# A change to a kernel

A Trainium2 kernel in raw Bass. Each change is traced through the code before it is run; then its result is given, and at the end why.

## The inputs

From the reference program:

~~~python
D_MODEL = 1024
BATCH = 1
SEQ = 256
DEPTH = 2
HEAD_DIM = 64
N_BRANCH = 4
BRANCH_WIDTH = D_MODEL // N_BRANCH
POOL_WINDOWS = (2, 4, 8, 16)
N_POOL_GROUPS = len(POOL_WINDOWS)
POOL_GROUP = BRANCH_WIDTH // N_POOL_GROUPS
CONV_K = 3
MOBA_HEADS = BRANCH_WIDTH // HEAD_DIM
MOBA_BLOCK = 256
MOBA_TOPK = 3
MOBA_Q_CHUNK = 64
FOX_HEADS = BRANCH_WIDTH // HEAD_DIM
FOX_Q_BLOCK = 128
D_FF = 4 * D_MODEL
ROPE_THETA = 500000.0
ROPE_DIM = HEAD_DIM // 4
ALPHA = (2 * DEPTH) ** 0.25
BETA = (8 * DEPTH) ** -0.25
LN_EPS = 1e-5
FORGET_BIAS_INIT = 2.0
IN_SPLIT_WIDTHS = (BRANCH_WIDTH,) * 10 + (FOX_HEADS, N_BRANCH * D_MODEL)
IN_WIDTH = 10 * BRANCH_WIDTH + FOX_HEADS + N_BRANCH * D_MODEL
FORGET_COL0 = 10 * BRANCH_WIDTH
GRID_W = 64
CTX_LEN = 256
DIFF_HEADS = 4
DIFF_V_DIM = 2 * HEAD_DIM
WIN_Q_HEADS = 8
WIN_KV_HEADS = 2
WINDOW = 128
WIN_BLOCK = 128
Q_BLOCK = 128
ROPE_BASE = 10000.0
DIFF_QK_W = DIFF_HEADS * 2 * HEAD_DIM
DIFF_VW = DIFF_HEADS * DIFF_V_DIM
N_GROUPS = 4
def setup_inputs(seed=0):
    out = dict(first_inputs(seed))
    for name, value in second_inputs(seed + 1).items():
        if name != "x":
            out[name + "_2"] = value
    return out
def setup_inputs(seed=0):
    import zlib
    import numpy as np
    out = dict(_drawn_inputs(seed))
    spreads = {}
    factors = {'pool_scale': 6.766,
     'b_up': 6.095,
     'ctx_2': 2.795,
     'attn_lambda_2': 45.306,
     'attn_subln_g_2': 35.561,
     'attn_sink_2': 8.0,
     'hy_conv_b_2': 8.0,
     'hy_ffn_b_2': 6.314,
     'hy_sin_freq_2': 8.0,
     'mod_b_2': 2.842}
    for name, (base, spread) in spreads.items():
        noise = np.random.default_rng([zlib.crc32(name.encode()), seed]).standard_normal(out[name].shape)
        drawn = base * np.exp(spread * noise) if base else spread * noise
        out[name] = jnp.asarray(drawn.astype(out[name].dtype))
    for name, factor in factors.items():
        out[name] = (out[name] * factor).astype(out[name].dtype)
    return out
~~~

## The kernel

This version passes the check below. Parts that the changes do not touch are left out, as marked.

~~~python
import math
from contextlib import ExitStack
import numpy as np
import concourse.bass as bass
from concourse import mybir
F32 = mybir.dt.float32
I32 = mybir.dt.int32
ALU = mybir.AluOpType
ACT = mybir.ActivationFunctionType
AX = mybir.AxisListType
P = 128
D = 1024
N = 256
TT = N // P
KC = D // P
# ... lines 16 to 26 left out
CAP = 64
# ... lines 28 to 110 left out
    for L in range(4):
# ... lines 112 to 116 left out
MOD_STEPS = modulation_steps()
FIRST_STEPS = 4
DOWN_BOTH = 5
def mod_slots():
    at, out = FIRST_STEPS, {}
    for l in range(2):
        beside = [("in", l, j) for j in range(13) if l or j >= 5] + [("up", l, j) for j in range(8)] \
            + [("dn", l, j) for j in range(7)]
        for key in beside:
# ... lines 126 to 130 left out
MOD_SLOTS = mod_slots()
def plan_pieces():
    out = []
    def step(key):
        if key in MOD_SLOTS:
            L, j, which = MOD_STEPS[MOD_SLOTS[key]]
# ... lines 137 to 166 left out
    for i, key in enumerate(out):
# ... lines 168 to 175 left out
def build(nc, a, out):
    pieces, place = plan_pieces()
    ctx = ExitStack()
    with ctx:
        def sb(name, shape, dt=F32):
            return ctx.enter_context(nc.sbuf_tensor(name, shape, dt))
        def sem(name):
            return ctx.enter_context(nc.semaphore(name))
        ring = sb("ring", [P, SLOTS, RING])
        small = sb("small", [P, SMALL_W])
        const = sb("const", [P, CONST_W])
        X = sb("X", [P, TT, D])
        XN = sb("XN", [P, TT, D])
        UT = sb("UT", [P, KC, N])
        lnrow = sb("lnrow", [P, 2, D])
        grow = sb("grow", [P, D])
        diag = sb("diag", [P, D])
        acc = sb("acc", [P, 2, 512])
        trig = sb("trig", [P, 2, N])
        modc = sb("modc", [P, 4, 48])
# ... lines 196 to 201 stand in the diff
        std = sb("std", [P, TT])
        rstd = sb("rstd", [P, TT])
        smax = sb("smax", [P, 64])
        ssum = sb("ssum", [P, 64])
        ssink = sb("ssink", [P, 64])
        lam = sb("lam", [P, 8])
        ART = 11008
        arena = sb("arena", [P, ART])
        banks = ctx.enter_context(nc.psum_tensor("banks", [P, BANKS + 2, 512], F32))
        def view(at, *dims):
            n = math.prod(dims)
            assert at + n <= ART, (at, dims)
            v = arena[:, at:at + n]
            if len(dims) == 2:
                v = v.rearrange("p (a b) -> p a b", b=dims[1])
            if len(dims) == 3:
                v = v.rearrange("p (a b c) -> p a b c", b=dims[1], c=dims[2])
            return v
        def S(name, i=0, n=None):
            o, w = SMALL[name]
            return small[:, o + i:o + (w if n is None else i + n)]
        def C(name, i=0, n=None):
            o, w = CONST[name]
            return const[:, o + i:o + (w if n is None else i + n)]
        posi = view(0, N).bitcast(I32)
        share = view(1024, 2, 512)
        XW = view(0, TT, D)
        PR = view(0, 16, N)
        VV = view(4096, 2, TT, N)
        Y = view(5120, 8, N)
        SM1, P1, PT1 = view(7168, 2, 256), view(7680, 4, 256), view(8704, 2, 256)
# ... lines 233 to 239 stand in the diff
        ftmp = view(9216, 2, 512)
        QK = view(0, 15, N)
        KX = view(3840, 6, N)
        VC = view(5376, 4, 640)
        HC = view(7936, KC, N)
# ... lines 245 to 249 left out
        KR = view(6144, TT, D)
        KI = lnrow
        SY = view(8192, TT, D)
# ... lines 253 to 283 left out
        acc_ready = sem("ada_sum_ready")
        merged_ready = sem("merged_ready")
# ... lines 286 to 291 left out
        softplus_ready = sem("softplus_ready")
        cum_ready = sem("forget_cumsum_ready")
        rope_ready = sem("rope_ready")
        pool_ready = sem("pool_ready")
        conv_ready = sem("conv_ready")
# ... lines 297 to 299 left out
        gate_ready = sem("gate_ready")
# ... lines 301 to 324 left out
        for L in (2, 3):
# ... lines 326 to 337 left out
        def piece(eng, key):
            s, use = place[key]
            eng.wait_ge(slot_full[s], 16 * use)
            return ring[:, s, :]
        def take(pe, name, hold=None):
            if hold is None:
                b = group_n[0] % BANKS
                group_n[0] += 1
            else:
                b = BANKS + hold
            if group_uses[b]:
                pe.wait_ge(evicted[b], group_uses[b])
            group_uses[b] += 1
            group_of[name] = (b, group_uses[b])
            return banks[:, b, :]
        def finish(ins, name):
            ins.then_inc(full[group_of[name][0]], 1)
        def filled(eng, name):
            b, use = group_of[name]
            eng.wait_ge(full[b], use)
            return banks[:, b, :]
        def emptied(ins, name):
            ins.then_inc(evicted[group_of[name][0]], 1)
        def wait_evicted(eng, name):
            b, use = group_of[name]
            eng.wait_ge(evicted[b], use)
        def release(key, name):
            b, use = group_of[name]
            released[key] = (full[b], use)
# ... lines 367 to 374 left out
        def units(L):
            us = []
            if L < 2:
                for m in range(2):
                    qc, kc = (8, 10) if m == 0 else (12, 14)
                    for h in range(4):
                        b = (h % 2) * HD
                        for i in range(TT):
# ... lines 383 to 389 stand in the diff
            else:
                for h in range(4):
                    for i in range(TT):
                        for m in range(2):
                            b = m * HD
                            us.append(dict(
                                name=(L, 0, h, i, m), nk=512, q=QK[b:b + HD, h, i * P:i * P + P],
                                keys=[(0, QK[b:b + HD, 8 + h, :]), (N, KX[b:b + HD, h, :])], fox=False, h=h, i=i,
                                mask=None, sink=None, pair=m,
# ... lines 399 to 401 left out
                for h in range(8):
                    b, g = (h % 2) * HD, h // 4
                    kc, kx = (12, 4) if g == h % 2 else (13, 5)
                    for i in range(TT):
                        us.append(dict(
                            name=(L, 1, h, i), nk=512, q=QK[b:b + HD, 4 + h // 2, i * P:i * P + P],
                            keys=[(0, QK[b:b + HD, kc, :]), (N, KX[b:b + HD, kx, :])], fox=False, h=h, i=i,
                            mask=C("wmask", 512 * i, 512), sink=sinkb[:, h:h + 1], pair=None,
# ... lines 410 to 428 left out
        def numbered(L):
            us = units(L)
            turn = 0
            for n, u in enumerate(us):
                u["n"] = n
                u["turn"] = turn
                if u["pair"] != 0:
                    turn += 1
            return us
        OUT_SRC = {0: MT, 1: MT, 2: None, 3: U}
# ... lines 439 to 445 left out
        def _(pe):
            pe.wait_ge(loaded, 16 * NPRO)
            def mm(o, lhs, rhs, start, stop):
                return nc.tensor.matmul(o, lhs, rhs, start=start, stop=stop)
            summed = [0]
            def modulation(until):
                for n in range(summed[0], until):
                    L, j, which = MOD_STEPS[n]
                    g = ("ada", L, j, which)
                    bank = take(pe, g, n % 2)
                    pe.wait_ge(acc_ready, n + 1)
                    for q in range(4):
                        x = mm(bank[:, q:q + 1], acc[:, n % 2, q * P:q * P + P], C("ones", 0, 1), True, True)
                    finish(x, g)
                    released[("ada", L, j)] = (acc_ready, n + 1)
                    summed[0] = n + 1
            def beside(*key):
                if key in MOD_SLOTS:
                    modulation(MOD_SLOTS[key])
            def gate_rows(L, i):
                for h in range(2):
                    g = ("rows", L, i, h)
                    bank = take(pe, g, h)
                    pe.wait_ge(diag_ready, 2 * L + i + 1)
                    finish(mm(bank, C("ones"), diag[:, h * 512:h * 512 + 512], True, True), g)
            def turn(name, src, ready=None, count=0):
                groups = [(take(pe, (name, c2)), c2) for c2 in range(KC // 2)]
                for t in range(TT):
                    if ready is not None:
                        pe.wait_ge(ready, count + t + 1)
                    for bank, c2 in groups:
                        for c in range(2):
                            x = nc.tensor.transpose(bank[:, c * N + t * P:c * N + t * P + P],
                                                    src[:, t, (2 * c2 + c) * P:(2 * c2 + c + 1) * P], C("ident"))
# ... lines 480 to 507 left out
            def first_pieces(name, kind, l, src, ready, count):
                groups = [(kind, l, j, q) for j in range(2) for q in range(2)]
                held = []
                for i, g in enumerate(groups):
                    if i == 3:
                        turn_tile(name, src, 1, ready, count)
                    held.append(take(pe, g))
                    pair_tile(held[i], name, wview((kind, l, g[2])), g[3] * N, 0)
                for bank, g in zip(held, groups):
                    finish(pair_tile(bank, name, wview((kind, l, g[2])), g[3] * N, 1), g)
                    if g[3]:
                        release((kind, l, g[2]), g)
                        beside(kind, l, g[2])
            def two_values(g, w, col, src):
                bank = take(pe, g)
                for t in range(TT):
                    for k in range(KC):
                        x = mm(bank[:, t * N:t * N + N], src[:, k, t * P:t * P + P], w[:, k, col:col + N],
                               k == 0, k == KC - 1)
# ... lines 527 to 533 stand in the diff
                        u = us[s]
                        g = ("s",) + u["name"]
# ... lines 536 to 549 stand in the diff
                        g = ("t",) + u["name"]
                        bank = take(pe, g)
                        pe.wait_ge(prob_ready, UNIT_BASE[L] + u["n"] + 1)
                        src = attention_tiles(L)[1]
                        slot = prob_slot(L, u) if u["pair"] is None else prob_slot(L, us[tr - 1])
                        for k in range(u["nk"] // P):
                            x = nc.tensor.transpose(bank[:, k * P:k * P + P], src[:, slot, k * P:k * P + P], C("ident"))
                        finish(x, g)
                    if pv is not None:
                        u = us[pv]
                        if u["first"]:
                            take(pe, ("o", L, u["name"][1], u["hold"]), u["hold"])
                        bank = banks[:, BANKS + u["hold"], :]
                        wait_evicted(pe, ("t",) + u["name"])
                        p0, p1, col = u["at"]
                        pt = attention_tiles(L)[2]
                        for t, v in enumerate(u["values"]):
                            x = mm(bank[p0:p1, col:col + P], v, pt[:, u["turn"] % 2, t * P:t * P + P],
# ... lines 568 to 573 stand in the diff
                    for hf in range(2):
                        g = ("wo", L, hf, t)
                        bank = take(pe, g)
                        for k in range(KC):
                            x = mm(bank, wo_lhs(L, k, t), w[hf][:, k, :], k == 0, k == KC - 1)
                        finish(x, g)
                for hf in range(2):
                    release(("wo", L, hf), ("wo", L, hf, 1))
            def block_one(l):
                if l == 0:
                    turn(("u", l), XN, xn_ready, 4 * l)
                    modulation(FIRST_STEPS)
# ... lines 586 to 589 left out
                for j in range(2 * l, 5):
                    w = wview(("in", l, j))
                    for q in range(2):
                        g = ("in", l, j, q)
                        if (j, q) in ((3, 0), (4, 1)):
                            two_values(g, w, q * N, UT)
                        else:
# ... lines 597 to 602 stand in the diff
                            g = ("rope", l, n)
# ... lines 604 to 615 stand in the diff
                wp = S(f"wpool{l}").rearrange("p (c d) -> p c d", d=HD)
                for c in range(2):
                    for r in (0, HD):
                        x = mm(bank[r:r + HD, c * N:c * N + N], wp[r:r + HD, c, :], PR[r:r + HD, c, :], True, True)
                finish(x, g)
# ... lines 621 to 647 stand in the diff
                turn_tile(("v", l), XW, 0, xn_ready, 4 * l + 3)
                first_pieces(("v", l), "up", l, XW, xn_ready, 4 * l + 4)
                for j in range(2, 8):
                    w = wview(("up", l, j))
                    for q in range(2):
                        pair_feature(("up", l, j, q), w, q * N, UT)
                    release(("up", l, j), ("up", l, j, 1))
                    beside("up", l, j)
                names = [("dn", l, t, hf) for t in range(TT) for hf in range(2)]
                down = [take(pe, g) for g in names]
                pe.wait_ge(hid_ready, 16 * (l + 1))
                def down_piece(j, tiles):
                    w = piece(pe, ("dn", l, j)).rearrange("p (k d) -> p k d", d=D)
# ... lines 661 to 686 left out
            def mixture(L):
# ... lines 688 to 698 left out
                mask = rt_small[:, 8:10, :]
# ... lines 700 to 713 left out
                        x = nc.tensor.transpose(bank[:, j * P:j * P + P], src[:, j * P:j * P + P], C("ident"))
# ... lines 715 to 770 left out
                            x = nc.tensor.transpose(bank[:, t * P:t * P + P], PW[:, t, :], C("ident"))
# ... lines 772 to 974 left out
        def _(act):
            steps = [0]
            def link(ins):
                steps[0] += 1
                ins.then_inc(act_step, 1)
                act.wait_ge(act_step, steps[0])
            A = nc.scalar.activation
            def modulate(name, dst, L, shift, cols=None):
                cols = modc[:, L, :] if cols is None else cols
                for c2 in (0, 1):
                    bank = filled(act, (name, c2))
                    for c in range(2):
                        k = 2 * c2 + c
                        x = A(dst[:, k, :], bank[:, c * N:c * N + N], ACT.Identity,
                              bias=cols[:, shift + k:shift + k + 1], scale=cols[:, shift + 8 + k:shift + 9 + k])
                    emptied(x, (name, c2))
            def modulate_tile(name, L, shift, t, halves):
                for h in halves:
                    bank = filled(act, (name, t, h))
                    for c in range(4):
                        k = 4 * h + c
# ... lines 996 to 1006 stand in the diff
                    w = piece(act, ("ada", L, j)).rearrange("p (k n) -> p k n", n=512)
                    if n >= 2:
                        act.wait_ge(acc_ready, n - 1)
                    A(share[:, n % 2, :], w[:, KC - 1, :], ACT.Copy, scale=cact[:, KC - 1:KC]).then_inc(share_ready, 1)
            norms = [0]
            def norm_std(*tiles):
                for t in tiles:
                    norms[0] += 1
                    act.wait_ge(var_ready, norms[0])
                    A(std[:, t:t + 1], mv[:, t, 1:2], ACT.Sqrt, bias=C("eps")).then_inc(std_ready, 1)
            def biased(g, dst, b0):
                bank = filled(act, g)
                for c in range(2):
                    x = A(dst[:, c, :], bank[:, c * N:c * N + N], ACT.Identity, bias=b0[:, c:c + 1])
# ... lines 1021 to 1027 stand in the diff
                    if e is not None:
                        u = us[e]
                        n, nk = u["n"], u["nk"]
                        act.wait_ge(max_ready, UNIT_BASE[L] + n + 1)
                        if L == 2 and n == 16:
                            act.wait_ge(prob_ready, UNIT_BASE[L] + n)
                        src = banks[:, group_of[("s",) + u["name"]][0], 0:nk] if u["mask"] is None else sm[:, n % 2, 0:nk]
                        col = UNIT_BASE[L] + n
                        x = A(pr[:, prob_slot(L, u), 0:nk], src, ACT.Exp, bias=smax[:, col:col + 1],
                              accum_out=ssum[:, col:col + 1])
                        if u["sink"] is not None:
                            x = A(ssink[:, col:col + 1], u["sink"], ACT.Exp, bias=smax[:, col:col + 1])
                        x.then_inc(exp_ready, 1)
                    if tr is not None:
# ... lines 1042 to 1047 stand in the diff
                    first_shares()
                    act.wait_ge(rest_loaded, 16 * NREST)
                    wait_evicted(act, ("ada", l, 3, "x"))
                    modulate(("u", l), UT, l, 0)
                    act.wait_ge(angle_ready, 1)
                    A(trig[:, :, :], trig[:, :, :], ACT.Sin).then_inc(trig_ready, 1)
                b = S(f"bin{l}")
                biased(("in", l, 0, 0), PR[:, 0:2], b[:, 0:2])
                biased(("in", l, 0, 1), PR[:, 2:4], b[:, 2:4])
# ... lines 1057 to 1077 stand in the diff
                    bv = b[:, 12:14] if m == 0 else b[:, 18:20]
# ... lines 1079 to 1093 stand in the diff
                norm_std(1, 1)
                modulate_tile(("v", l), l, 24, 1, (0,))
                for i in range(16):
                    g = ("up", l, i // 2, i % 2)
                    bank = filled(act, g)
                    if i >= 2:
                        act.wait_ge(hid_ready, 16 * l + i - 1)
                    for c in range(2):
                        x = A(rt[:, i % 2, c * N:c * N + N], bank[:, c * N:c * N + N], ACT.Relu,
                              bias=S(f"bup{l}", 2 * i + c, 1))
                    emptied(x, g)
                gate_rows(l, 1)
                if l == 0:
                    norm_std(0, 0)
                    wait_evicted(act, ("ada", 1, 3, "x"))
# ... lines 1109 to 1113 left out
            def mixture(L):
                act.wait_ge(rlog_ready, L - 1)
                A(rt_small[:, 2:4, :], rt_small[:, 0:2, :], ACT.Exp).then_inc(rexp_ready, 1)
# ... lines 1117 to 1120 left out
                def grouped():
                    def evict(name, e, dst, func=ACT.Copy):
                        b = SPOT[name][0]
                        act.wait_ge(m["g_full"][b], fillings(name, e))
                        A(dst, banks[:, b, 0:dst.shape[1]], func).then_inc(m["g_evicted"][b], 1)
# ... lines 1126 to 1131 left out
                def dense():
                    with act.Fori(0, NE) as e:
                        for gi in range(8):
                            b, r = gi % BANKS, gi // BANKS
                            act.wait_ge(m["d_full"][b], 1 + r + e * 2)
                            A(sg[:, b, :], banks[:, b, 0:N], ACT.Silu).then_inc(m["d_silu"], 1)
# ... lines 1138 to 1142 left out
            def attention_block():
                act.wait_ge(x_ready, 2 * 4)
                act.dma_start(XN[:, :, :], a["ctx_2"].rearrange("b (t p) d -> p (b t) d", p=P)).then_inc(ctx_loaded, 16)
                wait_evicted(act, ("ada", 2, 9, "x"))
# ... lines 1147 to 1164 left out
                for b in range(2):
                    act.wait_ge(clamp_ready, b + 1)
                    A(sq[:, b, :], QK[:, 2 * b:2 * b + 2, :].rearrange("p c n -> p (c n)"), ACT.Square).then_inc(square_ready, 1)
                for b in range(2):
                    bank = filled(act, ("rms", b))
                    A(sq[:, 2 + b, :], bank, ACT.Sqrt, bias=C("eps2"), scale=1.0 / P).then_inc(rmsstd_ready, 1)
                norm_std(0, 1)
            def hyena_block():
                wait_evicted(act, ("ada", 3, 9, "x"))
                modulate(("h", 3), UT, 3, 0)
                gate_rows(3, 0)
                for i in range(3):
                    act.wait_ge(sine_arg, i + 1)
                    A(hid[0:HD, 0, :], hid[0:HD, 1, :], ACT.Sin).then_inc(sine_done, 1)
                for o in range(2):
                    if o == 1:
                        filled(act, ("zi", 0, 3))
                    for kt in range(TT):
                        for hf in range(2):
                            for n, dst in enumerate((KR, KI)):
                                copied(("spec", o, kt, hf, n), dst[:, kt, hf * 512:hf * 512 + 512])
                    for t in range(TT):
                        for cg in range(2):
                            copied(("zt", o, t, cg), ZT[:, t, cg * 512:cg * 512 + 512])
                norm_std(0, 1)
# ... lines 1190 to 1195 stand in the diff
            mixture(2)
            norm_std(0, 1)
            hyena_block()
            modulate(("m", 3), UT, 3, 24)
# ... lines 1200 to 1202 left out
        def _(dve):
            steps = [0]
            V = nc.vector
            def link(ins):
                steps[0] += 1
                ins.then_inc(dve_step, 1)
                dve.wait_ge(dve_step, steps[0])
# ... lines 1210 to 1216 left out
            def mod_evict(until):
                for n in range(evicted_steps[0], until):
                    L, j, which = MOD_STEPS[n]
                    g = ("ada", L, j, which)
                    dst = modc[:, L, 4 * j:4 * j + 4] if which == "x" else modx[:, 4 * j:4 * j + 4]
                    one = 1.0 if j in (2, 3, 8, 9) else 0.0
                    emptied(V.scalar_tensor_tensor(out=dst, in0=filled(dve, g)[:, 0:4], scalar=one,
                                                   in1=S(f"bada{L}", 4 * j, 4), op0=ALU.add, op1=ALU.add), g)
                    evicted_steps[0] = n + 1
            def mod_step(n):
                mod_evict(n - 1)
                L, j, which = MOD_STEPS[n]
                w = piece(dve, ("ada", L, j)).rearrange("p (k n) -> p k n", n=512)
                c0 = 0 if L < 2 else 8 if which == "x" else 16
                dst = acc[:, n % 2, :]
                own = KC - 1 if n < FIRST_STEPS else KC
                if n < FIRST_STEPS:
                    dve.wait_ge(share_ready, n + 1)
                    link(V.scalar_tensor_tensor(out=dst, in0=w[:, 0, :], scalar=cact[:, c0:c0 + 1], in1=share[:, n % 2, :],
                                                op0=ALU.mult, op1=ALU.add))
                else:
                    link(V.tensor_scalar(dst, w[:, 0, :], cact[:, c0:c0 + 1], None, ALU.mult))
                for k in range(1, own):
                    x = V.scalar_tensor_tensor(out=dst, in0=w[:, k, :], scalar=cact[:, c0 + k:c0 + k + 1],
                                               in1=dst, op0=ALU.mult, op1=ALU.add)
# ... lines 1242 to 1247 stand in the diff
                        mod_evict(MOD_SLOTS[key])
                    mod_step(MOD_SLOTS[key])
                    if flush == "last":
                        mod_evict(MOD_SLOTS[key])
            def gate_diag(L, i):
                c0 = 16 + 24 * i
                wait_evicted(dve, ("ada", L, 5 + 6 * i, "x"))
                if 2 * L + i:
                    wait_evicted(dve, ("rows",) + ((L, 0) if i else (L - 1, 1)) + (1,))
                for c in range(KC):
                    x = V.tensor_scalar(diag[:, c * P:c * P + P], C("ident"), modc[:, L, c0 + c:c0 + c + 1], None, ALU.mult)
# ... lines 1259 to 1285 left out
            def finish_tiles(name, gate, tmp, k, plain=None):
                wait_evicted(dve, ("rows",) + gate + (1,))
# ... lines 1288 to 1316 left out
            def rotate(g, dst, cos, sin, tmp, done):
                bank = filled(dve, g)
# ... lines 1319 to 1321 left out
                emptied(x, g)
# ... lines 1323 to 1326 left out
                    x = V.tensor_tensor(dst[:, c, :], dst[:, c, :], tmp[:, c, :], ALU.add)
                x.then_inc(rope_ready, 1)
# ... lines 1329 to 1335 stand in the diff
                    if L == 2 and s in (12, 20):
                        b = 0 if s == 12 else 1
                        g = ("o", 2, 0, b)
                        dst = QK[:, 2 * b:2 * b + 2, :].rearrange("p c n -> p (c n)")
                        emptied(V.tensor_scalar(dst, filled(dve, g), SHRINK, 2.0 ** 33, ALU.mult, ALU.min), g)
                        wait_evicted(dve, g)
                        V.tensor_scalar(dst, dst, -(2.0 ** 33), None, ALU.max).then_inc(clamp_ready, 1)
                    if s < len(us):
                        u = us[s]
                        n, nk, g = u["n"], u["nk"], ("s",) + u["name"]
# ... lines 1346 to 1349 left out
                        if u["mask"] is None:
                            V.tensor_reduce(col, bank[:, 0:nk], AX.X, ALU.max, negate=True).then_inc(max_ready, 1)
                        else:
                            emptied(V.tensor_tensor_reduce(out=sm[:, n % 2, 0:nk], in0=bank[:, 0:nk], in1=u["mask"],
                                                           scale=1.0, scalar=-3e38, op0=ALU.add, op1=ALU.max,
# ... lines 1355 to 1359 left out
                                x = V.tensor_scalar(col, col, u["sink"], -1.0, ALU.max, ALU.mult)
                            x.then_inc(max_ready, 1)
                    if s:
                        u = us[s - 1]
                        n, nk, g = u["n"], u["nk"], ("s",) + u["name"]
# ... lines 1365 to 1370 left out
                        if u["mask"] is None:
                            emptied(x, g)
# ... lines 1373 to 1375 left out
                        p = pr[:, prob_slot(L, u), 0:nk]
                        if u["pair"] == 1:
                            link(V.tensor_tensor(total, total, lam[:, 5:6], ALU.mult))
                            p0 = pr[:, prob_slot(L, us[s - 2]), 0:nk]
                            dve.wait_ge(prob_ready, c)
                            x = V.scalar_tensor_tensor(out=p0, in0=p, scalar=total, in1=p0, op0=ALU.mult, op1=ALU.add)
# ... lines 1382 to 1387 stand in the diff
                link(reduced(trig[:, 1, :], trig[:, 0, :]))
                link(V.tensor_scalar(trig[:, 0, :], trig[:, 1, :], math.pi / 2, None, ALU.add))
                link(V.tensor_scalar(acc[:, 0, 0:N], trig[:, 0, :], math.pi, -2 * math.pi, ALU.is_gt, ALU.mult))
                link(V.tensor_tensor(trig[:, 0, :], trig[:, 0, :], acc[:, 0, 0:N], ALU.add))
                V.tensor_scalar(trig[:, 0, :], trig[:, 0, :], PI, -PI, ALU.min, ALU.max).then_inc(angle_ready, 1)
            def block_one(l):
                if l == 0:
# ... lines 1395 to 1398 left out
                    mod_evict(FIRST_STEPS)
                    wait_evicted(dve, ("ada", l, 3, "x"))
                    modulate(("u", l), UT, l, 0)
                    rotary_angles()
                else:
                    wait_evicted(dve, ("ada", l, 3, "x"))
# ... lines 1405 to 1432 left out
                V.tensor_tensor(Y[:, 2:4, :], Y[:, 2:4, :], PR[:, 2:4, :], ALU.mult).then_inc(conv_ready, 1)
# ... lines 1434 to 1437 left out
                dve.wait_ge(softplus_ready, l + 1)
                link(V.scalar_tensor_tensor(out=fg[0:4, 0, :], in0=fg[0:4, 0, :], scalar=0.0, in1=fg[0:4, 1, :],
                                            op0=ALU.min, op1=ALU.subtract))
                link(V.memset(fg[0:4, 1, :], 1.0))
# ... lines 1442 to 1462 stand in the diff
                        gate_diag(l, 0)
                finish_tiles(lambda t, hf: ("wo", l, hf, t), (l, 0), wtmp, 2 * l, plain=XW)
                wait_evicted(dve, ("ada", l, 9, "x"))
                modulate_tile(("v", l), l, 24, 1, 1)
                for i in range(16):
# ... lines 1468 to 1470 left out
                    if i % 2:
                        beside("up", l, i // 2, flush="last" if i == 15 else None)
# ... lines 1473 to 1483 left out
            def router(L):
# ... lines 1485 to 1542 left out
                scale, shift = (modc[:, L, o:o + KC].unsqueeze(2).to_broadcast([P, KC, CAP]) for o in (32, 24))
                link(V.tensor_tensor(XE, bank, scale, ALU.mult))
                emptied(V.tensor_tensor(XE, XE, shift, ALU.add), ("x0", L))
            def mixture(L):
# ... lines 1547 to 1552 left out
                def grouped():
# ... lines 1554 to 1558 left out
                    with dve.Fori(0, NE) as e:
# ... lines 1560 to 1568 left out
                        dve.wait_ge(m["g_evicted"][SPOT["gate"][0]], evictions("gate", e))
# ... lines 1570 to 1584 left out
                def dense():
# ... lines 1586 to 1603 left out
                    for t in range(TT):
                        V.tensor_tensor(ACC[:, t, :], ACC[:, t, :], grow[:, :], ALU.mult).then_inc(m["pw"], 1)
                    dve.wait_ge(m["pw"], 3)
                wait_evicted(dve, ("rows", L, 1, 1))
# ... lines 1608 to 1662 left out
            def hyena_block():
# ... lines 1664 to 1693 left out
                for o in range(2):
                    for t in range(TT):
                        for hf in range(2):
                            sl = slice(hf * 512, hf * 512 + 512)
                            gf, gb = ("ff", o, t, hf, 0), ("ff", o, t, hf, 1)
# ... lines 1699 to 1702 left out
                            wait_evicted(dve, gb)
# ... lines 1704 to 1759 left out
            def link(ins):
                steps[0] += 1
                ins.then_inc(pool_step, 1)
                pool.wait_ge(pool_step, steps[0])
# ... lines 1764 to 1803 left out
        def _(sp):
            rows = lambda w: w.rearrange("(k p) n -> p k n", p=P)
# ... lines 1806 to 1943 left out
~~~

## The check

Each version is built for the chip and then run in the instruction-level simulator with its race detector on. The run must end, and the outputs must be finite and agree with the reference within bounds. A version can fail by a data race, a semaphore race, a deadlock, NaN or inf, wrong values, a read of memory that it has not written, or a refusal by the build. The simulator fills memory that was never written with NaN and refuses most reads of bytes that still belong to an earlier tile.

## Change 1, to the kernel above

~~~diff
--- before.py
+++ after.py
@@ -196,6 +196,8 @@
         modx = sb("modx", [P, 16])
         cact = sb("cact", [P, 24])
         sinkb = sb("sinkb", [P, 8])
+        bhalf = sb("bhalf", [P, 64])
+        cumcol = sb("cumcol", [P, 8])
         rbias = sb("rbias", [P, NE])
         bn = sb("bn", [P, TT, 2, 6])
         mv = sb("mv", [P, TT, 2])
@@ -233,7 +235,8 @@
         padA, padB = view(7168, 2, 272), view(7712, 2, 272)
         fg = view(9216, 4, N)
         tmpV = view(10240, 2, N)
-        gs, gtmp = view(7168, 4, N), view(8192, 2, N)
+        gs, gtmp = view(0, 2, N), view(10240, 2, N)
+        fmask = view(512, 4, 384)
         MT = XN[:, :, :].rearrange("p t (c n) -> p (t c) n", n=N)
         wtmp = view(8704, 2, 512)
         HID, rt = view(0, 32, N), view(8192, 2, 512)
@@ -383,7 +386,8 @@
                             us.append(dict(
                                 name=(L, m, h, i), nk=P * (i + 1), q=PR[b:b + HD, qc + h // 2, i * P:i * P + P],
                                 keys=[(0, PR[b:b + HD, kc + h // 2, 0:P * (i + 1)])], fox=m == 1, h=h, i=i,
-                                mask=C("cmask", P * (1 - i), P * (i + 1)), sink=None, pair=None,
+                                mask=C("cmask", P * (1 - i), P * (i + 1)) if m == 0 else fmask[:, h, P * i:P * (2 * i + 1)],
+                                sink=None, pair=None,
                                 values=[VV[:, m, t, h * HD:h * HD + HD] for t in range(i + 1)],
                                 hold=m, at=(b, b + HD, (h // 2) * N + i * P), first=h == 0 and i == 0,
                                 last=h == 3 and i == 1))
@@ -527,7 +531,7 @@
                 finish(x, g)
             def wview(key, cols=512):
                 return piece(pe, key)[:, 0:8 * cols].rearrange("p (k n) -> p k n", n=cols)
-            def attention(L):
+            def attention(L, extra=None):
                 us = numbered(L)
                 for s, _, tr, pv in attention_steps(us):
                     if s is not None:
@@ -536,14 +540,7 @@
                         bank = take(pe, g)
                         for o, ks in u["keys"]:
                             n = ks.shape[-1]
-                            x = mm(bank[:, o:o + n], u["q"], ks, True, not u["fox"])
-                        if u["fox"]:
-                            h, i, nk = u["h"], u["i"], u["nk"]
-                            if h == 0 and i == 0:
-                                pe.wait_ge(cum_ready, L + 1)
-                            head = C("ident", h, 1)[0:4, :]
-                            mm(bank[:, 0:nk], fg[0:4, 2, i * P:i * P + P], head.to_broadcast([4, nk]), False, False)
-                            x = mm(bank[:, 0:nk], head.to_broadcast([4, P]), fg[0:4, 3, 0:nk], False, True)
+                            x = mm(bank[:, o:o + n], u["q"], ks, True, True)
                         finish(x, g)
                     if tr is not None:
                         u = us[tr]
@@ -568,6 +565,46 @@
                                    t == 0, t == len(u["values"]) - 1)
                         if u["last"]:
                             finish(x, ("o", L, u["name"][1], u["hold"]))
+                    if s is not None and extra is not None:
+                        extra(s)
+            def forget_bias(l):
+                pe.wait_ge(cum_ready, l + 1)
+                for h2 in range(2):
+                    g = ("cumrow", l, h2)
+                    bank = take(pe, g)
+                    for c in range(2):
+                        head = C("ident", 2 * h2 + c, 1)[0:4, :]
+                        x = mm(bank[:, c * N:c * N + N], head.to_broadcast([4, P]), fg[0:4, 3, :], True, True)
+                    finish(x, g)
+                g = ("cumcol", l)
+                bank = take(pe, g)
+                for i in range(TT):
+                    x = mm(bank[:, 4 * i:4 * i + 4], fg[0:4, 2, i * P:i * P + P], C("ident", 0, 4)[0:4, :], True, True)
+                finish(x, g)
+            def gated_branch(l, i):
+                n, hf, dc = i // 8, i // 4 % 2, i % 4
+                key = ("in", l, 5 + 2 * n + hf)
+                if i % 8 == 0 and n >= 2:
+                    wait_evicted(pe, ("o", l, n - 2, n - 2))
+                if i == 0:
+                    wait_evicted(pe, ("pool", l))
+                if i == 8:
+                    pe.wait_ge(conv_ready, l + 1)
+                br = piece(pe, ("br", l, n))[:, 0:2 * D].rearrange("p (k d) -> p k d", d=D)
+                w = wview(key)
+                g = ("gb", l, n, hf, dc)
+                bank = take(pe, g)
+                for k in range(KC):
+                    mm(bank[:, 0:N], w[:, k, dc * P:dc * P + P], UT[:, k, :], k == 0, k == KC - 1)
+                d = hf * 4 + dc
+                for k in range(2):
+                    x = mm(bank[:, N:2 * N], br[:, k, d * P:d * P + P], Y[:, 2 * n + k, :], k == 0, k == 1)
+                finish(x, g)
+                if dc == 3:
+                    release(key, g)
+                    beside(*key)
+                    if hf == 1:
+                        release(("br", l, n), g)
             def output_product(L):
                 w = [wview(("wo", L, hf)) for hf in range(2)]
                 for t in range(TT):
@@ -597,6 +634,13 @@
                             pair_feature(g, w, q * N, UT)
                     release(("in", l, j), g)
                     beside("in", l, j)
+                    if j == 2:
+                        g = ("forget", l)
+                        bank = take(pe, g)
+                        wf = S(f"wforget{l}").rearrange("p (k n) -> p k n", n=4)
+                        for k in range(KC):
+                            x = mm(bank[0:4, 0:N], wf[:, k, :], UT[:, k, :], k == 0, k == KC - 1)
+                        finish(x, g)
                     if j == 3:
                         for n, (jj, qq) in enumerate(((2, 0), (2, 1))):
                             wait_evicted(pe, ("in", l, jj, qq))
@@ -604,12 +648,6 @@
                             bank = take(pe, g)
                             x = mm(bank, C("perm1"), PR[:, 8 + 2 * n:10 + 2 * n, :], True, True)
                             finish(x, g)
-                g = ("forget", l)
-                bank = take(pe, g)
-                wf = S(f"wforget{l}").rearrange("p (k n) -> p k n", n=4)
-                for k in range(KC):
-                    x = mm(bank[0:4, 0:N], wf[:, k, :], UT[:, k, :], k == 0, k == KC - 1)
-                finish(x, g)
                 g = ("pool", l)
                 bank = take(pe, g)
                 pe.wait_ge(pool_ready, l + 1)
@@ -621,27 +659,10 @@
                 wait_evicted(pe, ("in", l, 4, 1))
                 pe.wait_ge(rope_ready, 2 * (l + 1))
                 wait_evicted(pe, ("in", l, 3, 1))
-                attention(l)
-                pe.wait_ge(conv_ready, l + 1)
-                for n in range(4):
-                    br = piece(pe, ("br", l, n))[:, 0:2 * D].rearrange("p (k d) -> p k d", d=D)
-                    if n >= 2:
-                        wait_evicted(pe, ("o", l, n - 2, n - 2))
-                    for hf in range(2):
-                        w = wview(("in", l, 5 + 2 * n + hf))
-                        for dc in range(4):
-                            g = ("gb", l, n, hf, dc)
-                            bank = take(pe, g)
-                            for k in range(KC):
-                                mm(bank[:, 0:N], w[:, k, dc * P:dc * P + P], UT[:, k, :], k == 0, k == KC - 1)
-                            d = hf * 4 + dc
-                            for k in range(2):
-                                x = mm(bank[:, N:2 * N], br[:, k, d * P:d * P + P], Y[:, 2 * n + k, :],
-                                       k == 0, k == 1)
-                            finish(x, g)
-                        release(("in", l, 5 + 2 * n + hf), g)
-                        beside("in", l, 5 + 2 * n + hf)
-                    release(("br", l, n), ("gb", l, n, 1, 3))
+                forget_bias(l)
+                attention(l, lambda s: gated_branch(l, s))
+                for i in range(16, 32):
+                    gated_branch(l, i)
                 gate_rows(l, 0)
                 pe.wait_ge(merged_ready, l + 1)
                 output_product(l)
@@ -996,11 +1017,12 @@
                         x = A(UT[:, k, t * P:t * P + P], bank[:, c * P:c * P + P], ACT.Identity,
                               bias=modc[:, L, shift + k:shift + k + 1], scale=modc[:, L, shift + 8 + k:shift + 9 + k])
                     emptied(x, (name, t, h))
-            def gate_rows(L, i):
+            def gate_rows(L, i, scale=1.0):
                 if 2 * L + i:
                     act.wait_ge(x_ready, 2 * (2 * L + i))
                 for h in range(2):
-                    copied(("rows", L, i, h), grow[:, h * 512:h * 512 + 512])
+                    g = ("rows", L, i, h)
+                    emptied(A(grow[:, h * 512:h * 512 + 512], filled(act, g), ACT.Copy, scale=scale), g)
             def first_shares():
                 for n in range(FIRST_STEPS):
                     L, j, _ = MOD_STEPS[n]
@@ -1021,7 +1043,7 @@
                 emptied(x, g)
             def copied(g, dst):
                 emptied(A(dst, filled(act, g), ACT.Copy), g)
-            def attention(L):
+            def attention(L, extra=None):
                 us = numbered(L)
                 sm, pr, pt = attention_tiles(L)
                 for _, e, tr, _ in attention_steps(us):
@@ -1042,6 +1064,25 @@
                         u = us[tr]
                         bank = filled(act, ("t",) + u["name"])
                         emptied(A(pt[:, u["turn"] % 2, 0:u["nk"]], bank[:, 0:u["nk"]], ACT.Copy), ("t",) + u["name"])
+                    if e is not None and extra is not None:
+                        extra(e)
+            def gate(l, i):
+                n, d = i // 8, i % 8
+                g = ("gb", l, n, d // 4, d % 4)
+                bank = filled(act, g)
+                if i >= 2:
+                    n2, d2 = (i - 2) // 8, (i - 2) % 8
+                    wait_evicted(act, ("gb", l, n2, d2 // 4, d2 % 4))
+                A(gs[:, i % 2, :], bank[:, 0:N], ACT.Tanh, bias=bhalf[:, 32 * l + i:32 * l + i + 1], scale=0.5)\
+                    .then_inc(gate_ready, 1)
+            def forget_softplus(l):
+                bank = filled(act, ("forget", l))
+                x = A(fg[0:4, 0, :], bank[0:4, 0:N], ACT.Identity, bias=S(f"bforget{l}")[0:4, :])
+                emptied(x, ("forget", l))
+                wait_evicted(act, ("forget", l))
+                link(A(fg[0:4, 1, :], fg[0:4, 0, :], ACT.Abs))
+                link(A(fg[0:4, 1, :], fg[0:4, 1, :], ACT.Exp, scale=-1.0))
+                A(fg[0:4, 1, :], fg[0:4, 1, :], ACT.Ln, bias=C("ones", 0, 1)[0:4, :]).then_inc(softplus_ready, 1)
             def block_one(l):
                 if l == 0:
                     norm_std(0, 1)
@@ -1057,21 +1098,15 @@
                 biased(("in", l, 1, 0), PR[:, 4:6], b[:, 4:6])
                 biased(("in", l, 1, 1), PR[:, 6:8], b[:, 6:8])
                 biased(("in", l, 2, 1), PR[:, 10:12], b[:, 10:12])
+                forget_softplus(l)
                 copied(("in", l, 3, 0), VV[:, 0, :, :].rearrange("p t n -> p (t n)"))
                 biased(("in", l, 4, 0), PR[:, 14:16], b[:, 16:18])
                 copied(("in", l, 4, 1), VV[:, 1, :, :].rearrange("p t n -> p (t n)"))
-                bank = filled(act, ("forget", l))
-                x = A(fg[0:4, 0, :], bank[0:4, 0:N], ACT.Identity, bias=S(f"bforget{l}")[0:4, :])
-                emptied(x, ("forget", l))
-                wait_evicted(act, ("forget", l))
-                link(A(fg[0:4, 1, :], fg[0:4, 0, :], ACT.Abs))
-                link(A(fg[0:4, 1, :], fg[0:4, 1, :], ACT.Exp, scale=-1.0))
-                A(fg[0:4, 1, :], fg[0:4, 1, :], ACT.Ln, bias=C("ones", 0, 1)[0:4, :]).then_inc(softplus_ready, 1)
                 bank = filled(act, ("pool", l))
                 for c in range(2):
                     x = A(Y[:, c, :], bank[:, c * N:c * N + N], ACT.Copy, scale=S(f"pscale{l}", c, 1))
                 emptied(x, ("pool", l))
-                attention(l)
+                attention(l, lambda s: gate(l, s))
                 for m in range(2):
                     g = ("o", l, m, m)
                     bank = filled(act, g)
@@ -1079,15 +1114,9 @@
                     for c in range(2):
                         x = A(Y[:, 4 + 2 * m + c, :], bank[:, c * N:c * N + N], ACT.Identity, bias=bv[:, c:c + 1])
                     emptied(x, g)
-                for i in range(32):
-                    n, d = i // 8, i % 8
-                    g = ("gb", l, n, d // 4, d % 4)
-                    bank = filled(act, g)
-                    if i >= 4:
-                        n4, d4 = (i - 4) // 8, (i - 4) % 8
-                        wait_evicted(act, ("gb", l, n4, d4 // 4, d4 % 4))
-                    A(gs[:, i % 4, :], bank[:, 0:N], ACT.Sigmoid, bias=S(f"bgate{l}", i, 1)).then_inc(gate_ready, 1)
-                gate_rows(l, 0)
+                for i in range(16, 32):
+                    gate(l, i)
+                gate_rows(l, 0, 0.5)
                 norm_std(0, 0)
                 wait_evicted(act, ("ada", l, 9, "x"))
                 modulate_tile(("v", l), l, 24, 0, (0, 1))
@@ -1190,6 +1219,8 @@
             act.wait_ge(loaded, 16 * NPRO)
             A(cact[:, :], small[:, 0:24], ACT.Silu).then_inc(cact_ready, 1)
             for l in range(2):
+                link(A(bhalf[:, 32 * l:32 * l + 32], S(f"bgate{l}"), ACT.Copy, scale=0.5))
+            for l in range(2):
                 block_one(l)
             attention_block()
             modulate(("m", 2), UT, 2, 24)
@@ -1242,6 +1273,23 @@
                     if k < own - 1:
                         link(x)
                 x.then_inc(acc_ready, 1)
+            def mod_part(n, part):
+                L, j, which = MOD_STEPS[n]
+                if part == 0:
+                    mod_evict(n - 1)
+                w = piece(dve, ("ada", L, j)).rearrange("p (k n) -> p k n", n=512)
+                c0 = 0 if L < 2 else 8 if which == "x" else 16
+                dst = acc[:, n % 2, :]
+                for k in (2 * part, 2 * part + 1):
+                    if k == 0:
+                        x = V.tensor_scalar(dst, w[:, 0, :], cact[:, c0:c0 + 1], None, ALU.mult)
+                    else:
+                        x = V.scalar_tensor_tensor(out=dst, in0=w[:, k, :], scalar=cact[:, c0 + k:c0 + k + 1],
+                                                   in1=dst, op0=ALU.mult, op1=ALU.add)
+                    if k < KC - 1:
+                        link(x)
+                    else:
+                        x.then_inc(acc_ready, 1)
             def beside(*key, flush=None):
                 if key in MOD_SLOTS:
                     if flush == "first":
@@ -1329,7 +1377,7 @@
                 done[0] += 1
                 dve.wait_ge(rope_ready, done[0])
             roped = [0]
-            def attention(L):
+            def attention(L, extra=None):
                 us = numbered(L)
                 sm, pr, _ = attention_tiles(L)
                 for s in range(len(us) + 1):
@@ -1382,6 +1430,46 @@
                         else:
                             x = V.tensor_scalar(p, p, total, None, ALU.mult)
                         x.then_inc(prob_ready, 1)
+                    if extra is not None:
+                        extra(s)
+            def gated_branch(l, i):
+                n, d = i // 8, i % 8
+                g = ("gb", l, n, d // 4, d % 4)
+                dve.wait_ge(gate_ready, 32 * l + i + 1)
+                bank = filled(dve, g)
+                dst = MT[:, d, :] if n == 0 else gtmp[:, i % 2, :]
+                emptied(V.scalar_tensor_tensor(out=dst, in0=gs[:, i % 2, :], scalar=1.0, in1=bank[:, N:2 * N],
+                                               op0=ALU.add, op1=ALU.mult), g)
+                if n:
+                    wait_evicted(dve, g)
+                    x = V.tensor_tensor(MT[:, d, :], MT[:, d, :], gtmp[:, i % 2, :], ALU.add)
+                    if i < 31:
+                        link(x)
+                    else:
+                        x.then_inc(merged_ready, 1)
+            def attention_beside(l, s):
+                if s:
+                    gated_branch(l, s - 1)
+                if s < 16:
+                    key = ("in", l, 5 + s // 4)
+                    if key in MOD_SLOTS:
+                        mod_part(MOD_SLOTS[key], s % 4)
+            def forget_bias(l):
+                g = ("cumcol", l)
+                emptied(V.tensor_copy(cumcol[:, :], filled(dve, g)[:, 0:8]), g)
+                wait_evicted(dve, g)
+                for h in range(4):
+                    g = ("cumrow", l, h // 2)
+                    bank = filled(dve, g)
+                    for i in range(TT):
+                        nk = P * (i + 1)
+                        o = h % 2 * N
+                        x = V.scalar_tensor_tensor(out=fmask[:, h, P * i:P * i + nk], in0=bank[:, o:o + nk],
+                                                   scalar=cumcol[:, 4 * i + h:4 * i + h + 1],
+                                                   in1=C("cmask", P * (1 - i), nk), op0=ALU.add, op1=ALU.add)
+                    if h % 2:
+                        emptied(x, g)
+                wait_evicted(dve, ("cumrow", l, 1))
             def rotary_angles():
                 dve.wait_ge(rest_loaded, 16 * NREST)
                 link(V.tensor_scalar(trig[:, 1, :], posi[:, :], C("invf"), None, ALU.mult))
@@ -1442,21 +1530,10 @@
                 link(V.tensor_tensor_scan(fg[0:4, 2, :], fg[0:4, 1, :], fg[0:4, 0, :], 0.0, ALU.mult, ALU.add))
                 V.tensor_scalar(fg[0:4, 3, :], fg[0:4, 2, :], -1.0, None, ALU.mult).then_inc(cum_ready, 1)
                 dve.wait_ge(pool_ready, l + 1)
-                attention(l)
-                for i in range(32):
-                    n, d = i // 8, i % 8
-                    g = ("gb", l, n, d // 4, d % 4)
-                    dve.wait_ge(gate_ready, 32 * l + i + 1)
-                    bank = filled(dve, g)
-                    dst = MT[:, d, :] if n == 0 else gtmp[:, i % 2, :]
-                    emptied(V.tensor_tensor(dst, gs[:, i % 4, :], bank[:, N:2 * N], ALU.mult), g)
-                    if n:
-                        wait_evicted(dve, g)
-                        x = V.tensor_tensor(MT[:, d, :], MT[:, d, :], gtmp[:, i % 2, :], ALU.add)
-                        if i < 31:
-                            link(x)
-                        else:
-                            x.then_inc(merged_ready, 1)
+                forget_bias(l)
+                attention(l, lambda s: attention_beside(l, s))
+                for i in range(16, 32):
+                    gated_branch(l, i)
                     if i % 4 == 3:
                         beside("in", l, 5 + i // 4, flush="first" if i == 31 else None)
                     if i == 23:
~~~

### Trace

1. The hunks, in order.
   - New SBUF `bhalf` [P,64] and `cumcol` [P,8].
   - `gs` moves to arena 0-511, `gtmp` to 10240-10751, and the new `fmask` takes 512-2047.
   - Fox units (m == 1) take their mask from `fmask`.
   - PE attention drops the two fox matmuls and gains `extra`. PE `forget_bias` and `gated_branch` are added, the forget product moves to after j == 2, and gated pieces 0-15 run inside attention.
   - ACT: `gate_rows` gains a scale, sigmoid becomes tanh, `forget_softplus` moves, gates run inside attention, and `bhalf` is filled at the start.
   - DVE: `mod_part`, `gated_branch`, `attention_beside` and `forget_bias` are added.

2. Space. The new SBUF is 72 floats, 288 bytes per partition. The total cannot be formed because sizes such as `RING` and `SLOTS` are left out. The growth is small.

3. Does `gs` at 0-511 hit live data? `PR` is `view(0, 16, N)`, so `gs` covers PR chunks 0 and 1. The PE pool product reads them after `pool_ready`. ACT evicts `("pool", l)` before attention, so that product has completed before the first `Tanh` write. `gs[:, i % 2]` is rewritten at i = 2 after `wait_evicted` on gb 0, whose eviction is attached to the DVE reader of `gs`. At i = 16 the same wait is on gb 14. This closes.

4. Does `fmask` at 512-2047 hit live data? That is PR chunks 2 to 7. The attention units read chunks 8 to 15 only. The conv branch's last printed read is `PR[:, 2:4]` with `conv_ready`, on DVE itself, and linked DVE instructions follow it. The Trainium skill (VectorE page) warns only of same-engine read-after-write; here a later write follows a read, with waited-on instructions between. The mask slices are 0:128 for i = 0 and 128:384 for i = 1, and `forget_bias` writes exactly those for h = 0..3. The final `wait_evicted(("cumrow", l, 1))` covers the last write before attention reads it.

5. Is the forget bias the same value? `fg[2]` supplies the per-query column and `fg[3]`, its negative, the per-key row. `cumcol` column 4i+h is head h of tile i, since the right operand is the 4x4 identity. DVE adds row, column and cmask, and each instruction has one PSUM tensor input. The row group packs two heads of 256 columns, 512 fp32, one bank. The values agree with the removed matmuls. Fox units now read `sm`, since their mask is not None.

6. Gate arithmetic: `(tanh(x/2) + 1) * b` is twice `sigmoid(x) * b`, and `gate_rows(l, 0, 0.5)` halves the row that multiplies the merged product. With plain use of that row the result matches. `gtmp` shares `tmpV`, whose printed name points to earlier DVE rotation; its users are partly left out.

7. Is `bhalf` filled from loaded data? It reads `S("bgate0")` and `S("bgate1")` after `act.wait_ge(loaded, 16 * NPRO)`, while ACT's first reads of these gate biases formerly came after `rest_loaded`. Which columns of `small` each load brings is left out, so this is an open risk of reading unwritten bytes, not a finding.

8. DVE parts: s = 0..3 run parts 0..3 of the slot of `("in", l, 5)`. Part 3 covers k = 6 and 7, and k = 7 increments `acc_ready`. Before step 4, `mod_evict(3)` has nothing left to do. At s = 8, slot 6 would call `mod_evict(5)`, which waits for step 4's bank to be filled by PE. So PE must issue step 4 inside attention.

9. PE side: `gated_branch` at dc == 3 does `beside(*key)`, which calls `modulation(MOD_SLOTS[key])`. At i = 3 the key is `("in", 0, 5)`. Slots start from `at = FIRST_STEPS`; the assignment lines are left out, but with consecutive numbering this is slot 4. `modulation(4)` adds nothing because four steps are already summed. At i = 7 the key is `("in", 0, 6)`, slot 5, and `modulation(5)` issues step n = 4.

10. Which bank does step 4 take? `bank = take(pe, g, n % 2)` gives hold 0, bank BANKS+0. Attention holds that same bank: `take(pe, ("o", L, u["name"][1], u["hold"]), u["hold"])` with `hold=m`, so m = 0 occupies BANKS+0 from the first pv step. There are 16 units, m = 0 being 0..7. The lag tables in `attention_steps` are left out, but `P1` has 4 slots and `pt` 2, so unit 0's pv falls a few trips after s = 0 and before s = 7.

11. Can that take pass? `take` waits `evicted[b] >= group_uses[b]`, and this count includes the "o" group. The only eviction of `("o", l, 0, 0)` is ACT's `emptied(x, g)` in `for m in range(2)`, placed after the whole of ACT's `attention(l, ...)`.
    - ACT must first run exp for units 8..15, each needing `max_ready` from DVE, which needs score groups 8..15 from PE.
    - PE is parked at the take after s = 7 and never issues score 8. In addition, the "o" group has not had unit 7's values, so its finish has not been issued either.
    - DVE stops at score 8, ACT at `max_ready`, and PE at `evicted`. The cycle is closed.

12. Could another slot numbering avoid it? The gated pieces reach `beside` at s = 3, 7, 11 and 15 with j = 5..8. Consecutive step numbers alternate between the two hold banks, and bank 0 stays held from the first pv to the end of attention. A step of even n issued at s = 7, 11 or 15 blocks. The pieces from i = 16 on come after the loop, but PE does not reach them. In the old code every `beside` of these keys came after attention, when ACT could evict both "o" groups.

13. Remaining places. `MT` (XN) is now written during attention; PE's printed reads of XN precede it through filled banks. Conv data in `Y[:, 2:4]` is guarded at i == 8 by `conv_ready`, and pool data by `wait_evicted(("pool", l))` at i == 0. The i = 16 waits on the "o" groups fall after the loop, so they cause no cycle themselves.

14. Weighing. The modulation step on a hold bank inside attention stops PE on every schedule under the printed lines, in layer 0. The load split behind `bhalf` would be met earlier but rests on unseen lines. The forecast is a deadlock around PE's `take` for modulation step 4.

Verdict before the run: it deadlocks (chance of passing: 5 in 100).

### Result

The version deadlocked.

~~~text
DeadlockException: Deadlock detected!
simulate(): machine quiescent with 11 timeline(s) still parked — deadlock:
  Core 0: PE waits for ACT, ACT waits for PE.
  The program has branches, so an instruction said to be still to come may never run.
  Core 0: PE is stuck at I-459 (EventSemaphore, just before kernel.py:453): bank_evicted6 (Sem124) is 2 and must be >= 3. ACT I-5427 (Activation, kernel.py:1115) would add 1, but comes 37 instructions after I-5363, where ACT is stuck; 37 more instructions would add to it.
  Core 0: ACT is stuck at I-5363 (Activation, kernel.py:1066): bank_full2 (Sem112) is 7 and must be >= 8. PE I-468 (Matmult, kernel.py:553) would add 1, but comes 7 instructions after I-459, where PE is stuck; 62 more instructions would add to it.
  Core 0: PL is stuck at I-9996 (DMACopy, kernel.py:1852): x_ready (Sem136) is 0 and must be >= 2. DVE I-6987 (TensorScalarPtr, kernel.py:1331) would add 1, but comes 208 instructions after I-6627, where DVE is stuck; 15 more instructions would add to it.
  Core 0: SP is 
~~~

## Trying a fix

Steps 9 to 11 found it: bank_evicted6 is hold bank 0, PE I-459 is step 4's `take`, and ACT I-5427 is the "o" eviction behind ACT's wait at I-5363. Sums inside attention need rotating banks, and DVE must empty the last before piece 19.

~~~diff
--- before.py
+++ after.py
@@ -453,9 +453,9 @@
                 return nc.tensor.matmul(o, lhs, rhs, start=start, stop=stop)
             summed = [0]
-            def modulation(until):
+            def modulation(until, held=True):
                 for n in range(summed[0], until):
                     L, j, which = MOD_STEPS[n]
                     g = ("ada", L, j, which)
-                    bank = take(pe, g, n % 2)
+                    bank = take(pe, g, n % 2 if held else None)
                     pe.wait_ge(acc_ready, n + 1)
                     for q in range(4):
@@ -603,5 +603,6 @@
                 if dc == 3:
                     release(key, g)
-                    beside(*key)
+                    if key in MOD_SLOTS:
+                        modulation(MOD_SLOTS[key], i >= 16)
                     if hf == 1:
                         release(("br", l, n), g)
@@ -1455,4 +1456,6 @@
                     if key in MOD_SLOTS:
                         mod_part(MOD_SLOTS[key], s % 4)
+                elif ("in", l, 8) in MOD_SLOTS:
+                    mod_evict(MOD_SLOTS[("in", l, 8)])
             def forget_bias(l):
                 g = ("cumcol", l)
~~~

The sums no longer wait on the "o" groups. A rotating bank returns after six takes; DVE empties the sums of trips 7 and 11 at s = 8 and 12. The sum of trip 15 would otherwise wait for piece 19, which likely needs its bank; the new eviction at s = 16 closes that. Risks left are the left-out lags and ring plan, the `bhalf` load and the halved row, all hidden until now; a pass is more likely than not. Chance of passing: 77 in 100.

The patched version passed the check.

The run confirms that the hold-bank cycle is gone; the patched version was not run on a chip. The patch cures it. Each sum inside attention now uses a bank that scores and gated pieces could take; the DVE parts stay inside attention. "The sums no longer wait on the "o" groups" holds only there: the sums from piece 19 on still take hold banks, after the loop. The eviction at s = 16, not tested alone, rests on left-out lags. "all hidden until now" is false of `bhalf`: ACT fills it before `block_one`, and ACT had already passed that.

## Why change 1 failed

The deciding rule comes from the code: a hold bank cannot be retaken until its eviction, and here that eviction lies behind PE's own later work. Formerly these modulation steps came after PE's attention loop, when ACT could empty both "o" groups. The engines wait on the same semaphores on a chip, so it would hang there too (not run).

The trace in hindsight. The trace's forecast was right; steps 10 and 11 decided it.

Step 11 is false in "ACT at `max_ready`": ACT is parked at `filled(act, ("t",) + u["name"])`, on a transposed probability tile. The cycle is still closed.

Step 5 is false in "Fox units now read `sm`": the removed line gave both m == 0 and m == 1 the `cmask` mask, so fox units already read `sm` before the change. The forecast does not rest on it.

Step 13 puts both waits on the "o" groups at i = 16; the code puts the second at i = 24. Both still fall after the loop.

Step 9's slot numbering and step 10's lag rested on left-out lines. The message bears out that the "o" group held the bank, but does not give the trip number. Step 11's "DVE stops at score 8" is also unconfirmed.

Steps 6 and 7 left `gtmp` and `bhalf` open. The patched version keeps both unchanged, so the check accepts them.

To carry over. When work is moved inside a loop that holds a PSUM bank, list every bank it takes, by fixed index or in rotation, and check that the eviction each take waits for does not need output that this engine issues only after that take.
